# Two-layer trunk with gated convolutions and two kinds of local attention

A Trainium2 kernel in Tile, and a series of changes to it. Each change is traced through the code, then its result is given.

The kernel runs two layers over a 1024 by 2048 activation held transposed, in four chunks of 512 columns. A list of jobs drives `pe`: each job multiplies one weight tile, split into high and low parts, with one or two placed chunks, and calls `point` after every eight matmuls. `point` advances Python generators: `evs` empties PSUM, `units` runs attention blocks popped from `waiting`, `bg` stages and places chunks, and `taps` feeds convolution steps to `dve`. Intermediate Q, K, V, gate, bias and result arrays go through DRAM tiles on the `sp` queue. Under `tc.manual_schedule()` each engine follows the order in which this code emits its instructions, while semaphores and tile slots order the engines against each other.

## The inputs

The reference program's inputs, by name, type and shape:

~~~text
x: float32 [1, 2048, 1024]
norm_g: float32 [2, 1024]
w_in: float32 [2, 1024, 3584]
w_out: float32 [2, 1024, 1024]
conv_a_w: float32 [2, 31, 256]
conv_a_b: float32 [2, 256]
ln_a_g: float32 [2, 256]
ln_a_b: float32 [2, 256]
conv_b_w: float32 [2, 3, 256]
swa_sink: float32 [2, 4]
na_rpb: float32 [2, 4, 15, 31]
final_norm_g: float32 [1024]
~~~

## The kernel

This version passes the check below.

~~~python
from contextlib import ExitStack, contextmanager
import concourse.bass as bass
from concourse import mybir
from concourse.masks import make_identity
from concourse._compat import with_exitstack
F32 = mybir.dt.float32
I32 = mybir.dt.int32
F32R = mybir.dt.float32r
AF = mybir.ActivationFunctionType
ALU = mybir.AluOpType
PSUM = bass.MemoryType.PSUM
DRAM = bass.MemoryType.DRAM
DEPTH = 2
SEQ = 2048
DM = 1024
P = 128
KT = DM // P
CH = 512
NCH = SEQ // CH
NET = 28
EPS = 1e-6
BIG = 1e30
DROWS = [(0, 12), (4, 16), (12, 16), (20, 12)]
DCOLS = [(0, 24), (8, 32), (24, 32), (40, 24)]
ROW_M0 = [4, 0, 0, 0]
COL_M0 = [8, 0, 0, 0]
RPW = 47
RPR = 24
TYP = [0, 1, 1, 2]
def window(i, j):
    R, C = DROWS[i][1], DCOLS[j][1]
    return (15, 5, C) if (R, C) == (16, 24) else (R, 4, C)
def mask_layout():
    offs, tot = {}, 0
    for ti, i in enumerate((0, 1, 3)):
        for tj, j in enumerate((0, 1, 3)):
            n = window(i, j)[0] * DCOLS[j][1]
            offs[(ti, tj)] = (tot, n, i, j)
            tot += n
    return offs, tot
MOFF, MTOT = mask_layout()
PG, PAW, PBW, PAB, PLG, PLB = 0, 8, 70, 76, 78, 80
NPAR = 82
GW = 30 + CH + 15
TB, TH, XTB, GA, GB = 6, 2, 4, 4, 4
QSB, PRB, PTB = 2, 3, 2
GRP = 8
RU, RD = 3, 3
PF, UNITS, SPACING = 7, 4, 5
PF_LATE, UNITS_LATE, SPACING_LATE = 4, 5, 3
LEAD = 0.0
KSB, VTB, WB = 3, 3, 3
E_A_U, E_A_V, E_A_Z = 0, 2, 4
E_B_B, E_B_C, E_B_X, E_B_Z = 6, 8, 10, 12
E_C_Q, E_C_K, E_C_V, E_C_Z = 14, 16, 17, 18
E_D_Q, E_D_K, E_D_V, E_D_Z = 20, 22, 24, 26
@with_exitstack
def trunk(ctx, tc, xT, w_in, w_out, par, sink, rpb, fg, trig, cmask, dmask, out):
    nc = tc.nc
    pe, act, dve, pool, sp = nc.tensor, nc.scalar, nc.vector, nc.gpsimd, nc.sync
    def mkpool(name, bufs=1, **kw):
        return ctx.enter_context(tc.tile_pool(name=name, bufs=bufs, **kw))
    const = mkpool("const")
    slot = mkpool("slot")
    wp = mkpool("wp")
    gp = mkpool("gp")
    ap_ = mkpool("attn")
    dr = mkpool("dr", space=DRAM)
    ps = mkpool("ps", space=PSUM)
    uid = [0]
    def T(pool_, shape, dt, tag, bufs, name=None):
        uid[0] += 1
        return pool_.tile(shape, dt, tag=tag, bufs=bufs, name=f"{name or tag}_{uid[0]}")
    def f(ap):
        return ap.bitcast(F32)
    @contextmanager
    def prio(d):
        tc.cur_priority += d
        yield
        tc.cur_priority -= d
    def cs(c):
        return slice(c * CH, (c + 1) * CH)
    def xrows(src, k, c):
        return src[2 * k * P:(2 * k + 2) * P, cs(c)].rearrange("(k p) t -> p k t", p=P)
    from collections import deque
    clk = {"pe": 0.0, "dve": 0.0}
    class Counted:
        def __init__(self, eng):
            self.eng = eng
        def __getattr__(self, name):
            fn = getattr(self.eng, name)
            def call(*a, **kw):
                out = kw.get("out")
                n = 1
                if out is not None:
                    for step in out.ap[1:]:
                        n *= step[1]
                clk["dve"] = max(clk["dve"], clk["pe"] - 1.0) + 0.12 + n * 1.15e-3
                return fn(*a, **kw)
            return call
    dve = Counted(dve)
    def mm(out, lhsT, rhs, start, stop, cost):
        pe.matmul(out=out, lhsT=lhsT, rhs=rhs, start=start, stop=stop)
        clk["pe"] += cost
    par_t = [const.tile([P, NPAR], F32, name=f"par{l}") for l in range(DEPTH)]
    ident = const.tile([P, P], F32, name="ident")
    ones = const.tile([P, P], F32, name="ones")
    cm = const.tile([P, 3 * P], F32, name="cm")
    fg_t = const.tile([P, KT], F32, name="fg_t")
    RC = [const.tile([P, 4 * NCH], F32, name=f"rc{l}") for l in range(DEPTH + 1)]
    def dram(name, shape, dt=F32):
        return dr.tile(shape, dt, name=name)
    LP = []
    for l in range(DEPTH):
        L = {"par": par_t[l]}
        L["aw"] = L["par"][:, PAW:PAW + 62]
        L["bw"] = L["par"][:, PBW:PBW + 6]
        for nm, w in (("lbh", 2), ("lbq", 2), ("sink", 4), ("nsink", 4)):
            L[nm] = const.tile([P, w], F32, name=f"{nm}{l}")
        L["KD"] = [dram(f"KD{l}_{p}", [2, P, SEQ]) for p in range(2)]
        L["QD"] = [dram(f"QD{l}_{p}", [2, 64, SEQ // P, 2 * P]) for p in range(2)]
        L["KC"] = [dram(f"KC{l}", [2, P, SEQ])]
        L["QC"] = [dram(f"QC{l}_{p}", [2, 64, SEQ // P, 2 * P]) for p in range(2)]
        L["VC"] = dram(f"VC{l}", [P, 2, SEQ // P, P])
        L["VD"] = [dram(f"VD{l}_{p}", [64, 32, 2 * P]) for p in range(2)]
        L["G"] = [dram(f"G{l}_{e}", [P, SEQ]) for e in range(8)]
        L["Y"] = [dram(f"Y{l}_{e}", [P, 2, SEQ]) for e in range(4)]
        L["X"] = dram(f"X{l}", [DM, SEQ])
        L["rep"] = dram(f"rep{l}", [P, 4 * RPR * RPW])
        L["bias"] = dram(f"bias{l}", [4, P, MTOT])
        LP.append(L)
    evs, bg, units, taps = [], [], [], deque()
    waiting, done = deque(), set()
    gap = [0]
    pace = {"spacing": SPACING, "units": UNITS, "pf": PF}
    def advance(lst):
        for g in list(lst):
            if next(g, "end") == "end":
                lst.remove(g)
    def point():
        advance(evs)
        advance(units)
        gap[0] += 1
        if waiting and gap[0] >= pace["spacing"] and len(units) < pace["units"] and waiting[0][0]() :
            gap[0] = 0
            g = waiting.popleft()[1]()
            units.append(g)
            next(g)
        advance(bg)
        while taps and clk["dve"] < clk["pe"] + LEAD:
            if next(taps[0], "end") == "end":
                taps.popleft()
    def idle_until(cond):
        n = 0
        while not cond():
            point()
            clk["pe"] += 1.8
            n += 1
            assert n < 4000, "nothing more happens"
    def hold(n):
        for _ in range(n):
            yield
    def split(src, hi, lo, eng=None):
        act.copy(out=hi, in_=src)
        (eng or dve).tensor_tensor(out=lo, in0=src, in1=f(hi), op=ALU.subtract)
    def pairs(pool_, dt, tag, nb, n=4):
        ts = [T(pool_, [P, 2, CH], dt, tag, nb) for _ in range(n)]
        return [t[:, i] for t in ts for i in range(2)]
    def new_slot(s):
        return (pairs(slot, F32R, f"s{s}h", 4), pairs(slot, F32R, f"s{s}l", 4))
    def whole(v, k):
        a = v[k]
        return bass.AP(tensor=a.tensor, offset=a.offset, ap=[a.ap[0], [CH, 2], [1, CH]])
    def rsqrt_cols(r, v, dim):
        sh = v.shape
        t = T(gp, [P, 4], F32, "rn", 4)[:sh[0], :sh[1]]
        x = T(gp, [P, 4], F32, "rn", 4)[:sh[0], :sh[1]]
        dve.tensor_scalar(out=x, in0=v, scalar1=1.0 / dim, scalar2=EPS, op0=ALU.mult, op1=ALU.add)
        dve.tensor_scalar(out=t.bitcast(I32), in0=x.bitcast(I32), scalar1=1, scalar2=None,
                          op0=ALU.logical_shift_right)
        dve.tensor_scalar(out=r.bitcast(I32), in0=t.bitcast(I32), scalar1=-1, scalar2=0x5F3759DF,
                          op0=ALU.mult, op1=ALU.add)
        for i in range(3):
            dve.scalar_tensor_tensor(out=t, in0=r, scalar=0.25 ** i, in1=r, op0=ALU.mult, op1=ALU.mult)
            dve.tensor_tensor(out=t, in0=t, in1=x, op=ALU.mult)
            dve.scalar_tensor_tensor(out=r, in0=t, scalar=-3.0, in1=r, op0=ALU.add, op1=ALU.mult)
        dve.tensor_scalar(out=r, in0=r, scalar1=-0.125, scalar2=None, op0=ALU.mult)
    def col_sums(ps_, x, n):
        for b in range(0, n, P):
            m = min(P, n - b)
            mm(ps_[:m, b // P:b // P + 1], x[:, b:b + m], ones[:, 0:1], True, True, 0.1)
    def spread(r, n):
        rb = T(ps, [P, CH], F32, "s", 2, "rb")
        for b in range(0, n, P):
            m = min(P, n - b)
            mm(rb[:, b:b + m], r[:m, b // P:b // P + 1].broadcast_to([m, P]), ident[:m, :m], True, True, 0.12)
        return rb
    def rstd_steps(l, c, acc, key):
        pt = T(ps, [P, CH], F32, "s", 2, "cs")
        col_sums(pt, acc, CH)
        yield
        rsqrt_cols(RC[l][:, 4 * c:4 * c + 4], pt[:, 0:4], DM)
        done.add(key)
    def load_x(l, c, split_rows=False):
        src = xT if l == 0 else LP[l - 1]["X"]
        xts = []
        for k in range(KT // 2):
            t = T(gp, [P, 2, CH], F32, "xt", XTB)
            sp.dma_start(out=t, in_=xrows(src, k, c))
            xts += [t[:, 0], t[:, 1]]
        return xts
    def stat_steps(c, xts):
        acc = T(gp, [P, CH], F32, "t", TB, "acc")
        for k in range(KT):
            if k == 0:
                act.activation(out=acc, in_=xts[k], func=AF.Square)
            else:
                sq = T(gp, [P, CH], F32, "t", TB, "sq")
                act.activation(out=sq, in_=xts[k], func=AF.Square)
                (dve if c == 0 else pool).tensor_tensor(out=acc, in0=acc, in1=sq, op=ALU.add)
            if k % 2:
                yield
        yield from rstd_steps(0, c, acc, ("rc", 0, c))
    def stat_stream(c):
        xts = load_x(0, c)
        yield from hold(8)
        yield from stat_steps(c, xts)
    staged = {}
    def scale_steps(l, c, xts, per=2):
        rb = spread(RC[l][:, 4 * c:4 * c + 4], CH)
        yield
        rs = T(gp, [P, CH], F32, "t", TB, "rs")
        act.copy(out=rs, in_=rb)
        yield
        for k in range(KT):
            dve.scalar_tensor_tensor(out=xts[k], in0=xts[k], scalar=LP[l]["par"][:, PG + k:PG + k + 1], in1=rs,
                                     op0=ALU.mult, op1=ALU.mult)
            if k % per == per - 1:
                yield
        staged[(l, c)] = xts
    def stage_steps(l, c):
        while ("rc", l, c) not in done:
            yield
        xts = load_x(l, c)
        yield from hold(3)
        yield from scale_steps(l, c, xts)
    acts = {}
    def place_steps(l, c, s):
        while (l, c) not in staged:
            yield
        xts = staged.pop((l, c))
        hi, lo = new_slot(s)
        for k in range(KT):
            split(xts[k], hi[k], lo[k], pool if k % 2 else dve)
            if k % 2:
                yield
        acts[(l, c)] = (hi, lo)
    def place_y_steps(l, c, s):
        hi, lo = new_slot(s)
        for e in range(0, KT, 2):
            sp.dma_start(out=whole([f(x) for x in lo], e), in_=LP[l]["Y"][e // 2][:, :, cs(c)])
        yield from hold(2)
        for e in range(KT):
            split(f(lo[e]), hi[e], lo[e], pool if e % 2 else dve)
            if e % 2:
                yield
        acts[("y", l, c)] = (hi, lo)
    def put_k(dst, c, hl):
        sp.dma_start(out=dst[:, :, cs(c)].rearrange("s r t -> r s t"), in_=f(hl))
    def put_q(dst, c, hl):
        sp.dma_start(out=dst[:, :, 4 * c:4 * c + 4].rearrange("h r b x -> (h r) b x"),
                     in_=f(hl).rearrange("p b s q -> p b (s q)"))
    def ev_dk(l, p, c, pt):
        hl = T(gp, [P, 2, CH], F32R, "t2", TH)
        split(pt, hl[:, 0], hl[:, 1])
        yield
        put_k(LP[l]["KD"][p], c, hl)
    def ev_dq(l, p, c, pt):
        hl = T(gp, [P, 4, 2, P], F32R, "t2", TH)
        t = hl[:, :, 1]
        act.activation(out=f(t).rearrange("p j (a b) -> p a j b", a=8), func=AF.Copy, scale=-0.125,
                       in_=pt.rearrange("p (a j b) -> p a j b", j=4, a=8))
        split(f(t), hl[:, :, 0], t)
        yield
        put_q(LP[l]["QD"][p], c, hl)
    trigs = {}
    def load_trig(c):
        trigs[c] = T(gp, [P, 2, CH], F32, "xt", XTB, "trig")
        sp.dma_start(out=trigs[c], in_=trig[:, :, cs(c)])
    def ev_rope(l, kind, p, c, pt):
        sc = -0.125 if kind == "q" else 1.0
        hl = T(gp, [P, 4, 2, P], F32R, "t2", TH, "rhl")
        s0, s1 = (hl[:, :, 0], hl[:, :, 1]) if kind == "q" else (hl[:, 0:2], hl[:, 2:4])
        if kind == "k":
            s0, s1 = (x.rearrange("p a b t -> p (a b) t") for x in (s0, s1))
        raw, sw = f(s0), f(s1)
        blk = lambda x: x.rearrange("p (b t) -> p b t", t=P)
        tr = trigs[c]
        for q in range(4):
            o = q ^ 1
            act.activation(out=sw[32 * q:32 * q + 32], in_=blk(pt[32 * o:32 * o + 32]), func=AF.Copy, scale=sc)
        dve.scalar_tensor_tensor(out=raw, in0=blk(pt), scalar=sc, in1=blk(tr[:, 0]), op0=ALU.mult, op1=ALU.mult)
        pool.tensor_tensor(out=sw, in0=sw, in1=blk(tr[:, 1]), op=ALU.mult)
        yield
        yield
        dve.tensor_tensor(out=raw, in0=raw, in1=sw, op=ALU.add)
        split(raw, s1, s0)
        yield
        if kind == "q":
            put_q(LP[l]["QC"][p], c, hl)
        else:
            put_k(LP[l]["KC"][0], c, hl.rearrange("p (s a) b t -> p s (a b t)", s=2))
    def turned(pt):
        vt = T(gp, [P, CH], F32, "t", TB, "vt")
        act.copy(out=vt, in_=pt)
        yield
        tp = T(ps, [P, CH], F32, "pt", 2, "tv")
        for b in range(4):
            pe.transpose(out=tp[:, b * P:(b + 1) * P], in_=vt[:, b * P:(b + 1) * P], identity=ident)
        yield
        return tp
    def ev_vc(l, c, pt):
        tp = yield from turned(pt)
        hv = T(gp, [P, 8 * P], F32R, "t2", TH, "hv")
        hvv = hv.rearrange("t (g b s e) -> t b g s e", g=2, s=2, e=64)
        split(tp.rearrange("t (b g e) -> t b g e", g=2, e=64), hvv[:, :, :, 0, :], hvv[:, :, :, 1, :])
        yield
        sp.dma_start(out=LP[l]["VC"][:, :, 4 * c:4 * c + 4].rearrange("t g b x -> t g (b x)"),
                     in_=f(hv).rearrange("t (g y) -> t g y", g=2))
    def ev_vd(l, p, c, pt):
        tp = yield from turned(pt)
        hv = T(gp, [P, 4, 2, 2, 64], F32R, "t2", TH, "hv")
        split(tp.rearrange("t (b h e) -> t b h e", h=2, e=64), hv[:, :, :, 0, :], hv[:, :, :, 1, :])
        yield
        dst = LP[l]["VD"][p][:, 8 * c:8 * c + 8].rearrange("w (b a) x -> a w b x", a=2)
        for a in range(2):
            sp.dma_start(out=dst[a], in_=f(hv)[64 * a:64 * a + 64].rearrange("t b h s e -> t b (h s e)"))
    def tanh_half(pt):
        th = T(gp, [P, CH], F32, "t", TB, "th")
        act.activation(out=th, in_=pt, func=AF.Tanh, scale=0.5)
        return th
    def gate(pt):
        th = tanh_half(pt)
        g2 = T(gp, [P, CH], F32, "t", TB, "g2")
        dve.scalar_tensor_tensor(out=g2, in0=th, scalar=1.0, in1=pt, op0=ALU.add, op1=ALU.mult)
        return g2
    def ev_z(l, e, c, pt):
        g2 = gate(pt)
        yield
        sp.dma_start(out=LP[l]["G"][e][:, cs(c)], in_=g2)
    held, accs, gprev = {}, {}, {}
    def ev_av(l, e, c, pt):
        held[("th", e, c)] = tanh_half(pt)
        yield
    def ev_au(l, e, c, pt):
        L = LP[l]
        g = T(gp, [P, GW], F32, "gA", GA)
        if c == 0:
            dve.memset(g[:, 0:30], 0.0)
        else:
            dve.tensor_copy(out=g[:, 0:30], in_=gprev[(l, e)])
        if c == NCH - 1:
            dve.memset(g[:, 30 + CH:], 0.0)
        dve.scalar_tensor_tensor(out=g[:, 30:30 + CH], in0=held.pop(("th", e, c)), scalar=1.0, in1=pt,
                                 op0=ALU.add, op1=ALU.mult)
        if c < NCH - 1:
            gp_ = T(gp, [P, 30], F32, f"gp{e}", 2)
            dve.tensor_copy(out=gp_, in_=g[:, CH:CH + 30])
            gprev[(l, e)] = gp_
        taps.append(tap_steps(l, e, c, g))
        yield
    def tap_steps(l, e, c, g):
        L = LP[l]
        w = L["aw"]
        n = CH + (15 if c == NCH - 1 else 0)
        a = T(gp, [P, CH + 15], F32, "accA", 4)
        dve.tensor_scalar(out=a[:, :n], in0=g[:, 0:n], scalar1=w[:, e * 31:e * 31 + 1],
                          scalar2=L["par"][:, PAB + e:PAB + e + 1], op0=ALU.mult, op1=ALU.add)
        yield
        for k in range(1, 31):
            dve.scalar_tensor_tensor(out=a[:, :n], in0=g[:, k:k + n], scalar=w[:, e * 31 + k:e * 31 + k + 1],
                                     in1=a[:, :n], op0=ALU.mult, op1=ALU.add)
            yield
        accs[(l, e, c)] = a
        if (l, 0, c) in accs and (l, 1, c) in accs:
            bg.append(ln_steps(l, c))
    def ln_steps(l, c):
        while ("az", l, c) not in done:
            yield
        a = [accs.pop((l, e, c)) for e in range(2)]
        yield from conv_ln(l, c * CH - 15, CH, [x[:, :CH] for x in a])
        if c == NCH - 1:
            yield from conv_ln(l, SEQ - 15, 15, [x[:, CH:CH + 15] for x in a])
        done.add(("yA", l, c))
    def conv_ln(l, t0, n, a):
        L = LP[l]
        s = T(gp, [P, CH], F32, "t", TB, "lns")
        pool.tensor_tensor(out=s[:, :n], in0=a[0], in1=a[1], op=ALU.add)
        yield
        yield
        pm = T(ps, [P, CH], F32, "s", 2, "lnm")
        mm(pm[:, :n], ones, s[:, :n], True, True, 0.9)
        yield
        for e in range(2):
            dve.scalar_tensor_tensor(out=a[e], in0=pm[:, :n], scalar=-1.0 / 256, in1=a[e], op0=ALU.mult, op1=ALU.add)
        yield
        s2 = T(gp, [P, CH], F32, "t", TB, "lns2")
        s3 = s
        act.activation(out=s2[:, :n], in_=a[0], func=AF.Square)
        act.activation(out=s3[:, :n], in_=a[1], func=AF.Square)
        yield
        pool.tensor_tensor(out=s2[:, :n], in0=s2[:, :n], in1=s3[:, :n], op=ALU.add)
        yield
        yield
        pv = T(ps, [P, CH], F32, "s", 2, "lnv")
        col_sums(pv, s2, n)
        yield
        nb = (n + P - 1) // P
        m = min(n, P)
        r = T(gp, [P, 4], F32, "rl", 2)
        rsqrt_cols(r[:m, :nb], pv[:m, :nb], 256)
        yield
        yield
        rb = spread(r, n)
        yield
        for e in range(2):
            dve.scalar_tensor_tensor(out=a[e], in0=a[e], scalar=L["par"][:, PLG + e:PLG + e + 1], in1=rb[:, :n],
                                     op0=ALU.mult, op1=ALU.mult)
        yield
        v0 = max(0, -t0)
        for e in range(2):
            g2 = T(gp, [P, CH], F32, "t", TB, "ga")
            sp.dma_start(out=g2[:, v0:n], in_=L["G"][e][:, t0 + v0:t0 + n])
            th = s2
            act.activation(out=th[:, :n], in_=a[e], func=AF.Tanh, scale=0.5, bias=L["lbh"][:, e:e + 1])
            tb = T(gp, [P, CH], F32, "t", TB, "lntb")
            act.activation(out=tb[:, :n], in_=a[e], func=AF.Identity, bias=L["lbq"][:, e:e + 1], scale=0.25)
            yield
            dve.scalar_tensor_tensor(out=tb[:, :n], in0=th[:, :n], scalar=1.0, in1=tb[:, :n], op0=ALU.add, op1=ALU.mult)
            yield
            pool.tensor_tensor(out=tb[:, v0:n], in0=tb[:, v0:n], in1=g2[:, v0:n], op=ALU.mult)
            yield
            yield
            sp.dma_start(out=L["Y"][0][:, e, t0 + v0:t0 + n], in_=tb[:, v0:n])
    bprev = {}
    def ev_bc(l, e, c, pt):
        t = T(gp, [P, CH], F32, "t", TB, "bc")
        act.copy(out=t, in_=pt)
        held[("bc", e, c)] = t
        yield
    def ev_bx(l, e, c, pt):
        cx = T(gp, [P, CH + 3], F32, "gB", GB, "cx")
        if c == 0:
            dve.memset(cx[:, 0:2], 0.0)
        else:
            dve.tensor_copy(out=cx[:, 0:2], in_=bprev[(l, e)][:, 0:2])
        if c == NCH - 1:
            dve.memset(cx[:, CH + 2:CH + 3], 0.0)
        dve.tensor_tensor(out=cx[:, 2:2 + CH], in0=pt, in1=held.pop(("bc", e, c)), op=ALU.mult)
        if c < NCH - 1:
            bp = T(gp, [P, 3], F32, f"bp{e}", 2)
            dve.tensor_copy(out=bp[:, 0:2], in_=cx[:, CH:CH + 2])
            bprev[(l, e)] = bp
        held[("cx", e, c)] = cx
        yield
    def ev_bz(l, e, c, pt):
        held[("bz", e, c)] = gate(pt)
        yield
    def ev_bb(l, e, c, pt):
        L = LP[l]
        bgt = T(gp, [P, CH + 3], F32, "gB", GB, "bg")
        if c == 0:
            dve.memset(bgt[:, 0:1], 0.0)
        else:
            dve.tensor_copy(out=bgt[:, 0:1], in_=bprev[(l, e, "g")])
        dve.tensor_tensor(out=bgt[:, 1:1 + CH], in0=pt, in1=held.pop(("bz", e, c)), op=ALU.mult)
        if c < NCH - 1:
            bp = T(gp, [P, 1], F32, f"bpg{e}", 2)
            dve.tensor_copy(out=bp, in_=bgt[:, CH:CH + 1])
            bprev[(l, e, "g")] = bp
        n = CH + (1 if c == NCH - 1 else 0)
        cx = held.pop(("cx", e, c))
        w = L["bw"]
        a = T(gp, [P, CH + 3], F32, "gB", GB, "accB")
        dve.tensor_scalar(out=a[:, :n], in0=cx[:, 0:n], scalar1=w[:, e * 3:e * 3 + 1], scalar2=None, op0=ALU.mult)
        for k in (1, 2):
            dve.scalar_tensor_tensor(out=a[:, :n], in0=cx[:, k:k + n], scalar=w[:, e * 3 + k:e * 3 + k + 1],
                                     in1=a[:, :n], op0=ALU.mult, op1=ALU.add)
        yield
        pool.tensor_tensor(out=a[:, :n], in0=a[:, :n], in1=bgt[:, :n], op=ALU.mult)
        yield
        t0 = c * CH - 1
        v0 = max(0, -t0)
        sp.dma_start(out=L["Y"][1][:, e, t0 + v0:t0 + n], in_=a[:, v0:n])
        yield
        done.add(("yB", l, e, c))
    def softmax(S, t, add, mn, sm, init):
        dve.tensor_tensor_reduce(out=t, in0=S, in1=add, scale=1.0, scalar=init,
                                 op0=ALU.add, op1=ALU.min, accum_out=mn)
    def load_q(q, c, b):
        qs = T(ap_, [P, 4, P], F32R, "qs", QSB)
        for d in range(2):
            sp.dma_start(out=f(qs)[64 * d:64 * d + 64].rearrange("r (h s) t -> r h (s t)", h=2),
                         in_=q[:, :, 4 * c + b].rearrange("h r x -> r h x"))
        return qs
    ctxs = {}
    def ctx_d(l, i, p):
        L = LP[l]
        r0, nr = DROWS[i]
        ks = []
        for hh in range(2):
            k = T(ap_, [P, 2 * CH], F32, "ks", KSB).bitcast(F32R)
            sp.dma_start(out=f(k)[:, :nr * 64], in_=L["KD"][p][:, 64 * hh:64 * hh + 64, r0 * 64:(r0 + nr) * 64])
            ks.append(k)
        g = T(ap_, [P, CH], F32, "ag", 2)
        sp.dma_start(out=g, in_=L["G"][6 + p][:, cs(i)])
        return ks, g
    def ctx_c(l, c, g):
        L = LP[l]
        b0, b1 = max(0, 4 * c - 1), min(SEQ // P, 4 * c + 5)
        ks = T(ap_, [P, 2 * CH], F32, "ks", KSB).bitcast(F32R)
        sp.dma_start(out=f(ks)[:, :(b1 - b0) * P], in_=L["KC"][0][:, 64 * g:64 * g + 64, b0 * P:b1 * P])
        v = T(ap_, [P, 6, P], F32R, "vt", VTB)
        sp.dma_start(out=f(v)[:, :b1 - b0], in_=L["VC"][:, g, b0:b1])
        gt = T(ap_, [P, CH], F32, "ag", 2)
        sp.dma_start(out=gt, in_=L["G"][4 + g][:, cs(c)])
        return ks, v, gt
    def unit(l, kind, c, p, j):
        L = LP[l]
        if kind == "d":
            if j == 0:
                ctxs["d"] = ctx_d(l, c, p)
            kss, g = ctxs["d"]
            r0 = DROWS[c][0]
            c0 = DCOLS[j][0]
            R, rr, C = window(c, j)
            nk, kw, n = R // rr, rr * C, R * C
            o = MOFF[(TYP[c], TYP[j])][0]
            qs = load_q(L["QD"][p], c, j)
            t = T(ap_, [P, 2, CH], F32, "prob", PRB)
            sp.dma_start(out=t[:, :, :n], in_=L["bias"][2 * p:2 * p + 2, :, o:o + n].rearrange("h q n -> q h n"))
            yield from hold(pace["pf"] - 2)
            v = T(ap_, [P, 4, 2 * P], F32R, "vt", VTB)
            sp.dma_start(out=f(v)[:kw, :nk], in_=L["VD"][p][c0:c0 + C, r0:r0 + R].rearrange(
                "w (r g) x -> r w (g x)", r=rr))
            yield from hold(2)
        else:
            if j == 0:
                ctxs["c"] = ctx_c(l, c, p)
            ks, v, g = ctxs["c"]
            b0 = max(0, 4 * c - 1)
            b = 4 * c + j
            k0, k1 = max(0, b - 1), min(SEQ // P, b + 2)
            nk, kw, n = k1 - k0, P, (k1 - k0) * P
            m0 = (k0 - b + 1) * P
            qs = load_q(L["QC"][p], c, j)
            yield from hold(pace["pf"])
            t = T(ap_, [P, 2, CH], F32, "prob", PRB)
        mn = T(ap_, [P, 2], F32, "mn", 4)
        sm = T(ap_, [P, 2], F32, "sm", 4)
        Ss = []
        for hh in range(2):
            S = T(ps, [P, CH], F32, "s", 2)
            for s in range(2):
                if kind == "d":
                    Sv = S[:, :n].rearrange("q (g r c) -> q g r c", r=rr, c=C)
                    kv = kss[hh][:, :R * 64].rearrange("e (r g w) -> e g r w", r=rr, w=64)[:, :, :, c0:c0 + C]
                else:
                    Sv, kv = S[:, :n], ks[:, (k0 - b0) * P:(k1 - b0) * P]
                mm(Sv, qs[:, 2 * hh + s, :], kv, s == 0, s == 1, 0.19)
            Ss.append(S)
        yield
        for hh in range(2):
            if kind == "d":
                softmax(Ss[hh][:, :n], t[:, hh, :n], t[:, hh, :n], mn[:, hh:hh + 1], sm, 3e38)
            else:
                softmax(Ss[hh][:, :n], t[:, hh, :n], cm[:, m0:m0 + n], mn[:, hh:hh + 1], sm,
                        L["nsink"][:, 2 * p + hh:2 * p + hh + 1])
        if kind == "c":
            es = T(ap_, [P, 2], F32, "es", 4)
            dve.tensor_tensor(out=es, in0=mn, in1=L["sink"][:, 2 * p:2 * p + 2], op=ALU.add)
        yield
        for hh in range(2):
            act.activation(out=t[:, hh, :n], in_=t[:, hh, :n], func=AF.Exp, bias=mn[:, hh:hh + 1], scale=-1.0,
                           accum_out=sm[:, hh:hh + 1])
        if kind == "c":
            act.activation(out=es, in_=es, func=AF.Exp)
        yield
        if kind == "c":
            dve.tensor_tensor(out=sm, in0=sm, in1=es, op=ALU.add)
        dve.reciprocal(out=sm, in_=sm)
        for hh in range(2):
            act.activation(out=t[:, hh, :n], in_=t[:, hh, :n], func=AF.Copy, scale=sm[:, hh:hh + 1])
        yield
        yield
        tps = []
        for q0 in range(0, nk, 2):
            nb = min(2, nk - q0)
            tp = T(ps, [P, 2, 2, P], F32, "pt", 2)
            for b_ in range(nb):
                for hh in range(2):
                    kb = q0 + b_
                    pe.transpose(out=tp[:kw, b_, hh, :], in_=t[:, hh, kb * kw:(kb + 1) * kw], identity=ident)
                    clk["pe"] += 0.09
            tps.append((tp, nb))
        yield
        tiles = []
        for tp, nb in tps:
            pt = T(ap_, [P, 4, 2, P], F32R, "pth", PTB)
            src = tp.rearrange("k b h q -> k (b h) q")[:kw, :2 * nb]
            split(src, pt[:kw, :2 * nb, 0, :], pt[:kw, :2 * nb, 1, :])
            for b_ in range(nb):
                tiles.append([pt[:kw, 2 * b_ + hh].rearrange("k s q -> k (s q)") for hh in range(2)])
        yield
        yield
        O = T(ps, [P, 2, 2, P], F32, "o", 1)
        for hh in range(2):
            for kb in range(nk):
                vv = v[:kw, kb, P * hh:P * hh + P] if kind == "d" else v[:, k0 - b0 + kb, :]
                mm(O[:, hh].rearrange("e s q -> e (s q)"), vv, tiles[kb][hh], kb == 0, kb == nk - 1, 0.126)
        yield
        u = T(ap_, [64, 2, P], F32, "ou", 1)
        y = T(ap_, [P, P], F32, "oy", 1)
        act.copy(out=u, in_=O[64:128, :, 0, :])
        dve.tensor_tensor(out=u, in0=O[0:64, :, 0, :], in1=u, op=ALU.add)
        for hh in range(2):
            dve.tensor_tensor(out=y[64 * hh:64 * hh + 64], in0=O[0:64, hh, 1, :], in1=u[:, hh], op=ALU.add)
        yield
        if kind == "d":
            w = g.rearrange("e (a w) -> e a w", w=64)[:, :, 16 * j:16 * j + 16]
            yv = y.rearrange("e (a b) -> e a b", b=16)
        else:
            w, yv = g[:, j * P:(j + 1) * P], y
        dve.scalar_tensor_tensor(out=w, in0=yv, scalar=0.5, in1=w, op0=ALU.mult, op1=ALU.mult)
        yield
        if j == 3:
            yield
            sp.dma_start(out=L["Y"][3 if kind == "d" else 2][:, p, cs(c)], in_=g)
        done.add((kind, l, c, p, j))
    def add_units(l, kind, c, ready):
        built = ("bias", 0 if (l, c) == (0, 0) else 1)
        for p in range(2):
            for j in range(4):
                waiting.append((lambda: ready in done and built in done, lambda p=p, j=j: unit(l, kind, c, p, j)))
    def bias_steps(l):
        L = LP[l]
        W = 4 * RPR * RPW
        sp.dma_start(out=L["rep"], in_=rpb[l:l + 1, :].broadcast_to([P, W]))
        yield from hold(4)
        n = 15 * RPW + 32
        Ms = []
        for h in range(4):
            M = T(ap_, [P, 2 * CH], F32, "ks", KSB, "bm") if h < 3 else T(ap_, [P, 2 * CH], F32, "vt", VTB, "bm")
            base = L["rep"][0:1, :]
            src = bass.AP(tensor=base.tensor, offset=base.offset + h * RPR * RPW + 7 * RPW + 15,
                          ap=[[16 * W - RPW, 8], [W - 1, 16], [1, n]])
            sp.dma_start(out=M[:, :n], in_=src)
            Ms.append(M[:, :16 * RPW].rearrange("p (r c) -> p r c", c=RPW))
        for (o, sz, i, j) in MOFF.values():
            R, rr, C = window(i, j)
            mk = T(ap_, [P, CH], F32, "pth", PTB, "bmk")
            sp.dma_start(out=mk[:, :sz], in_=dmask[:, o:o + sz])
            r0, c0 = ROW_M0[i], COL_M0[j]
            mkv = mk[:, :sz].rearrange("p (g r c) -> p g r c", r=rr, c=C)
            yield
            yield
            for p in range(2):
                t = T(ap_, [P, 2, CH], F32, "prob", PRB, "bmo")
                for hh in range(2):
                    pool.tensor_tensor(out=t[:, hh, :sz].rearrange("p (g r c) -> p g r c", r=rr, c=C), in0=mkv,
                                       in1=Ms[2 * p + hh][:, r0:r0 + R, c0:c0 + C].rearrange(
                                           "p (r g) c -> p g r c", r=rr), op=ALU.subtract)
                yield
                sp.dma_start(out=L["bias"][2 * p:2 * p + 2, :, o:o + sz].rearrange("h q n -> q h n"), in_=t[:, :, :sz])
        done.add(("bias", l))
    stat = {}
    def xo_tile(l, c, dt):
        src = xT if l == 0 else LP[l - 1]["X"]
        if l == DEPTH - 1:
            if c % 2 == 0:
                if dt % 2 == 0:
                    held["xx"] = T(gp, [P, 2, CH], F32, "xt", XTB, "xf")
                    sp.dma_start(out=held["xx"], in_=xrows(src, dt // 2, c))
                return held["xx"][:, dt % 2]
            x = (T(gp, [P, GW], F32, "gA", GA, "xf") if dt >= 4 else T(gp, [P, CH + 3], F32, "gB", GB, "xf"))[:, :CH]
        else:
            x = T(gp, [P, CH + 3], F32, "gB", GB, "xo")[:, :CH]
        sp.dma_start(out=x, in_=src[dt * P:(dt + 1) * P, cs(c)])
        return x
    xos = {}
    def ev_out(l, dt, c, pt):
        x = xos[(l, c, dt)]
        dve.tensor_tensor(out=x, in0=x, in1=pt, op=ALU.add)
        yield
        if l < DEPTH - 1:
            sp.dma_start(out=LP[l]["X"][dt * P:(dt + 1) * P, cs(c)], in_=x)
        if dt == 0:
            acc = stat[(l, c)] = T(gp, [P, CH], F32, "sa", 1, "acc")
            act.activation(out=acc, in_=x, func=AF.Square)
        else:
            acc = stat[(l, c)]
            sq = T(gp, [P, CH], F32, "t", TB, "sq")
            act.activation(out=sq, in_=x, func=AF.Square)
            dve.tensor_tensor(out=acc, in0=acc, in1=sq, op=ALU.add)
        if dt == KT - 1:
            yield
            yield from rstd_steps(l + 1, c, acc, ("rc", l + 1, c))
            if l == DEPTH - 1:
                yield
                rb = spread(RC[l + 1][:, 4 * c:4 * c + 4], CH)
                yield
                rs = T(gp, [P, CH], F32, "t", TB, "rs")
                act.copy(out=rs, in_=rb)
                yield
                for k in range(KT):
                    xk = xos[(l, c, k)]
                    dve.scalar_tensor_tensor(out=xk, in0=xk, scalar=fg_t[:, k:k + 1], in1=rs, op0=ALU.mult, op1=ALU.mult)
                    sp.dma_start(out=out[k * P:(k + 1) * P, cs(c)], in_=xk)
                    if k % 2:
                        yield
    def load_w(job):
        raw = job["raw"] = T(wp, [P, KT, P], F32, "wraw", 2)
        sp.dma_start(out=raw, in_=job["src"])
    def split_w(job, hf):
        ws = job.setdefault("ws", [])
        ws.append((T(wp, [P, 4, P], F32R, "whi", WB), T(wp, [P, 4, P], F32R, "wlo", WB)))
        split(job["raw"][:, hf * 4:hf * 4 + 4, :], ws[hf][0], ws[hf][1], pool)
    jobs = []
    def job(src, keys, ev, pre=None, post=None):
        jobs.append({"src": src, "keys": keys, "ev": ev, "pre": pre, "post": post})
    def run(j):
        jb = jobs[j]
        nxt = jobs[j + 1:j + 3]
        if jb["pre"]:
            jb["pre"]()
        idle_until(lambda: all(k in acts for k in jb["keys"]))
        pts = [T(ps, [P, CH], F32, "mm", 3) for _ in jb["keys"]]
        seq = []
        for hf in range(2):
            for k_, pt in zip(jb["keys"], pts):
                a = acts[k_]
                for k in range(4):
                    for wi, ai in ((0, 0), (0, 1), (1, 0)):
                        seq.append((k_, pt, hf, wi, k, a[ai][4 * hf + k]))
        n = dict.fromkeys(jb["keys"], 0)
        work = [lambda: len(nxt) > 1 and load_w(nxt[1]), lambda: nxt and split_w(nxt[0], 0),
                lambda: nxt and split_w(nxt[0], 1)]
        step = 1 if len(pts) == 1 else 2
        for i, (k_, pt, hf, wi, k, rhs) in enumerate(seq):
            mm(pt, jb["ws"][hf][wi][:, k, :], rhs, n[k_] == 0, n[k_] == 3 * KT - 1, 0.228)
            n[k_] += 1
            if i % GRP == GRP - 1:
                g = i // GRP
                point()
                if g % step == 0 and g // step < 3:
                    work[g // step]()
                for k2, p2 in zip(jb["keys"], pts):
                    if n.get(k2) == 3 * KT:
                        n[k2] = -1
                        evs.append(jb["ev"](k2[-1], p2))
        if jb["post"]:
            jb["post"]()
    def wtile(l, et):
        return w_in[l, et]
    def in_jobs(l, half):
        A, B = ((0, 1), (2, 3))[half]
        D = [(E_D_K, lambda p: lambda c, pt: ev_dk(l, p, c, pt)),
             (E_D_V, lambda p: lambda c, pt: ev_vd(l, p, c, pt)),
             (E_D_Q, lambda p: lambda c, pt: ev_dq(l, p, c, pt)),
             (E_D_Z, lambda p: lambda c, pt: ev_z(l, 6 + p, c, pt))]
        lst = [(et + p, ev(p), None) for et, ev in D for p in range(2)]
        C = [(E_C_K, lambda c, pt: ev_rope(l, "k", 0, c, pt), lambda: [load_trig(c) for c in (A, B)]),
             (E_C_V, lambda c, pt: ev_vc(l, c, pt), None),
             (E_C_Q, lambda c, pt: ev_rope(l, "q", 0, c, pt), None),
             (E_C_Q + 1, lambda c, pt: ev_rope(l, "q", 1, c, pt), None),
             (E_C_Z, lambda c, pt: ev_z(l, 4, c, pt), None),
             (E_C_Z + 1, lambda c, pt: ev_z(l, 5, c, pt), None)]
        Aa = []
        for e in range(2):
            Aa += [(E_A_V + e, lambda c, pt, e=e: ev_av(l, e, c, pt), None),
                   (E_A_U + e, lambda c, pt, e=e: ev_au(l, e, c, pt), None)]
        for e in range(2):
            Aa.append((E_A_Z + e, lambda c, pt, e=e: ev_z(l, e, c, pt), None))
        Bb = []
        for e in range(2):
            Bb += [(E_B_C + e, lambda c, pt, e=e: ev_bc(l, e, c, pt), None),
                   (E_B_X + e, lambda c, pt, e=e: ev_bx(l, e, c, pt), None),
                   (E_B_Z + e, lambda c, pt, e=e: ev_bz(l, e, c, pt), None),
                   (E_B_B + e, lambda c, pt, e=e: ev_bb(l, e, c, pt), None)]
        if half == 0:
            order = lst + C + Aa + Bb
            marks = {7: ("qd", l, 0), 13: ("qc", l, 0), 19: [("az", l, 0), ("az", l, 1)]}
        else:
            order = lst + Aa + C + Bb
            marks = {7: ("qd", l, 1), 13: [("az", l, 2), ("az", l, 3)], 19: ("qc", l, 1)}
        def mark(i):
            ks = marks[i] if isinstance(marks[i], list) else [marks[i]]
            def late():
                yield from hold(8)
                for k in ks:
                    done.add(k)
            bg.append(late())
        N = len(order)
        def emit(i, keys, last):
            et, ev, pre = order[i]
            job(wtile(l, et), keys, ev, pre if keys[0][-1] == A or len(keys) == 2 else None,
                (lambda: mark(i)) if last and i in marks else None)
        for i in range(RU):
            emit(i, [(l, A)], False)
        for i in range(RU):
            emit(i, [(l, B)], True)
        for i in range(RU, N - RD):
            emit(i, [(l, A), (l, B)], True)
        for i in range(N - RD, N):
            emit(i, [(l, A)], False)
        first = len(jobs) - 1
        for i in range(N - RD, N):
            emit(i, [(l, B)], True)
        return first, len(jobs) - 1
    def out_jobs(l, half):
        ends = []
        for c in ((0, 1), (2, 3))[half]:
            for dt in range(KT):
                def pre(dt=dt, c=c):
                    if l == DEPTH - 1 and c % 2:
                        idle_until(lambda: not taps)
                    def get():
                        if dt == 0:
                            yield from hold(2)
                        for d in ((0, 1, 2) if dt == 0 else (dt + 2,)):
                            if d < KT:
                                xos[(l, c, d)] = xo_tile(l, c, d)
                    bg.append(get())
                job(w_out[l, dt], [("y", l, c)], lambda c_, pt, dt=dt: ev_out(l, dt, c_, pt), pre, None)
            ends.append(len(jobs) - 1)
        return ends
    def y_ready(l, c):
        need = [(k, l, c, p, j) for k in "dc" for p in range(2) for j in range(4)]
        for cc in {c, min(c + 1, NCH - 1)}:
            need += [("yA", l, cc)] + [("yB", l, e, cc) for e in range(2)]
        return all(k in done for k in need)
    def then(i, *gens):
        old = jobs[i]["post"]
        def post():
            if old:
                old()
            for g in gens:
                bg.append(g())
        jobs[i]["post"] = post
    def y_place(l, c, s):
        def g():
            while not y_ready(l, c):
                yield
            yield from hold(2)
            yield from place_y_steps(l, c, s)
        return g
    i00 = in_jobs(0, 0)
    i01 = in_jobs(0, 1)
    o00 = out_jobs(0, 0)
    i10 = in_jobs(1, 0)
    o01 = out_jobs(0, 1)
    i11 = in_jobs(1, 1)
    o10 = out_jobs(1, 0)
    o11 = out_jobs(1, 1)
    def after_trig(l, c):
        return lambda: stage_steps(l, c)
    pl = lambda l, c, s: (lambda: place_steps(l, c, s))
    then(i00[0] - 8, lambda: stage_steps(0, 2))
    then(i00[0], pl(0, 2, 0), lambda: stage_steps(0, 3))
    then(i00[1], pl(0, 3, 1))
    for l, (ia, oa) in ((0, (i01, o00)), (1, (i11, o10))):
        then(ia[0], y_place(l, 0, 0))
        then(ia[1], y_place(l, 1, 1))
    then(o00[0], lambda: stage_steps(1, 0), pl(1, 0, 0))
    then(o00[1], lambda: stage_steps(1, 1), pl(1, 1, 1))
    then(i10[0], y_place(0, 2, 0))
    then(i10[1], y_place(0, 3, 1))
    then(o01[0], lambda: stage_steps(1, 2), pl(1, 2, 0))
    then(o01[1], lambda: stage_steps(1, 3), pl(1, 3, 1))
    then(o10[0], y_place(1, 2, 0))
    then(o10[1], y_place(1, 3, 1))
    def late():
        pace.update(spacing=SPACING_LATE, units=UNITS_LATE, pf=PF_LATE)
        return
        yield
    then(i10[1], late)
    for l in range(DEPTH):
        add_units(l, "d", 0, ("qd", l, 0))
        add_units(l, "c", 0, ("qc", l, 0))
        if l == 0:
            waiting.append((lambda: not units, lambda: bias_steps(1)))
        for kind, c in (("d", 1), ("d", 2), ("c", 1), ("c", 2), ("d", 3), ("c", 3)):
            add_units(l, kind, c, ("q" + kind, l, 1))
    with tc.manual_schedule():
        x0 = load_x(0, 0)
        sp.dma_start(out=par_t[0], in_=par[0])
        load_w(jobs[0])
        x1 = []
        for k in range(4):
            t = (T(ap_, [P, 2, CH], F32, "prob", PRB) if k < PRB else
                 T(ap_, [P, 2 * CH], F32, "ks", KSB).rearrange("p (k t) -> p k t", k=2))
            sp.dma_start(out=t, in_=xrows(xT, k, 1))
            x1 += [t[:, 0], t[:, 1]]
        load_w(jobs[1])
        make_identity(nc, ident)
        dve.memset(ones, 1.0)
        for g in (stat_steps(0, x0),):
            for _ in g:
                pass
        for hf in range(2):
            split_w(jobs[0], hf)
        for _ in scale_steps(0, 0, x0):
            pass
        for _ in place_steps(0, 0, 0):
            pass
        def second():
            yield from stat_steps(1, x1)
            yield from scale_steps(0, 1, x1)
            yield from place_steps(0, 1, 1)
        def consts():
            yield from hold(3)
            sp.dma_start(out=cm, in_=cmask)
            sp.dma_start(out=fg_t, in_=fg)
            for l, L in enumerate(LP):
                if l > 0:
                    sp.dma_start(out=L["par"], in_=par[l])
                sp.dma_start(out=L["sink"], in_=sink[l:l + 1, :].broadcast_to([P, 4]))
            yield from hold(6)
            for l, L in enumerate(LP):
                w = L["par"][:, PAW:PBW + 6]
                dve.tensor_scalar(out=w, in0=w, scalar1=0.5, scalar2=None, op0=ALU.mult)
                dve.tensor_scalar(out=L["lbh"], in0=L["par"][:, PLB:PLB + 2], scalar1=0.5, scalar2=None, op0=ALU.mult)
                dve.tensor_scalar(out=L["lbq"], in0=L["par"][:, PLB:PLB + 2], scalar1=0.25, scalar2=None, op0=ALU.mult)
                dve.tensor_scalar(out=L["nsink"], in0=L["sink"], scalar1=-1.0, scalar2=None, op0=ALU.mult)
        def early():
            while (0, 1) not in acts:
                yield
            yield from bias_steps(0)
        def stats23():
            while (0, 1) not in acts:
                yield
            yield from stat_stream(2)
            yield from stat_stream(3)
        bg.extend([second(), consts(), early(), stats23()])
        for j in range(len(jobs)):
            run(j)
        idle_until(lambda: not (evs or units or bg or taps or waiting))
def _constants():
    import numpy as np
    inv = (10000.0 ** (-np.arange(0, 64, 2, dtype=np.float64) / 64)).astype(np.float32)
    ang = np.arange(SEQ, dtype=np.float32)[None, :] * inv[:, None]
    c, s = np.cos(ang).astype(np.float32), np.sin(ang).astype(np.float32)
    cos = np.ascontiguousarray(np.tile(c, (4, 1)))
    sin = np.ascontiguousarray(np.concatenate([-s, s, -s, s], 0))
    q = np.arange(P)[:, None]
    k = np.arange(3 * P)[None, :] - P
    cmask = np.where(np.abs(k - q) <= P, 0.0, BIG).astype(np.float32)
    dmask = np.zeros((P, MTOT), np.float32)
    a, b = np.arange(P) // 16, np.arange(P) % 16
    for (o, n, i, j) in MOFF.values():
        kr0, kc0 = DROWS[i][0], DCOLS[j][0]
        R, rr, C = window(i, j)
        qr, qc = 8 * i + a, 16 * j + b
        r0, c0 = np.clip(qr - 4, 0, 24), np.clip(qc - 8, 0, 48)
        kr, kc = kr0 + np.arange(R), kc0 + np.arange(C)
        rok = (kr[None] >= r0[:, None]) & (kr[None] < r0[:, None] + 8)
        cok = (kc[None] >= c0[:, None]) & (kc[None] < c0[:, None] + 16)
        ok = rok[:, :, None] & cok[:, None, :]
        m = np.where(ok, 0.0, BIG).reshape(P, rr, R // rr, C)
        dmask[:, o:o + n] = m.transpose(0, 2, 1, 3).reshape(P, n)
    return np.ascontiguousarray(np.stack([cos, sin], 1)), cmask, dmask
def kernel(**inputs):
    import numpy as np
    import concourse.bacc as _bacc
    import concourse.tile as _tile
    from concourse.bass_utils import run_bass_kernel_spmd as _run
    g = {k: np.asarray(v) for k, v in inputs.items()}
    def vec(a):
        return a.reshape(DEPTH, -1, P).transpose(0, 2, 1)
    def taps(a):
        return a.reshape(DEPTH, a.shape[1], 2, P).transpose(0, 3, 2, 1).reshape(DEPTH, P, -1)
    par = np.concatenate([vec(g["norm_g"]), taps(g["conv_a_w"]), taps(g["conv_b_w"]), vec(g["conv_a_b"]),
                          vec(g["ln_a_g"]), vec(g["ln_a_b"])], axis=2)
    rpb = np.zeros((DEPTH, 4, RPR, RPW), g["na_rpb"].dtype)
    rpb[:, :, 4:19, 8:39] = g["na_rpb"]
    trig, cmask, dmask = _constants()
    ins = [
        ("xT", g["x"][0].T),
        ("w_in", g["w_in"].reshape(DEPTH, KT, P, NET, P).transpose(0, 3, 2, 1, 4)),
        ("w_out", g["w_out"].reshape(DEPTH, KT, P, KT, P).transpose(0, 3, 2, 1, 4)),
        ("par", par),
        ("sink", g["swa_sink"]),
        ("rpb", rpb.reshape(DEPTH, -1)),
        ("fg", g["final_norm_g"].reshape(KT, P).T),
        ("trig", trig), ("cmask", cmask), ("dmask", dmask),
    ]
    nc = _bacc.Bacc("TRN2", target_bir_lowering=False, num_devices=1)
    arrays, args = {}, []
    for name, a in ins:
        a = np.ascontiguousarray(a)
        arrays[f"in_{name}_dram"] = a
        args.append(nc.dram_tensor(f"in_{name}_dram", a.shape, mybir.dt.from_np(a.dtype), kind="ExternalInput").ap())
    args.append(nc.dram_tensor("out_0_dram", (DM, SEQ), F32, kind="ExternalOutput").ap())
    with _tile.TileContext(nc, schedule_with_timeline_sim=True) as tc:
        trunk(tc, *args)
    r = _run(nc, [arrays], core_ids=[0])
    return np.ascontiguousarray(r.results[0]["out_0_dram"].T).reshape(1, SEQ, DM)
~~~

## The check

Each version is built for the chip and then run in the instruction-level simulator with its race detector on. The run must end, and the outputs must be finite and agree with the reference within bounds. A version can fail by a data race (a PSUM bank conflict among them), a semaphore race, a deadlock, NaN or inf, wrong values, a read of memory that it has not written, or a refusal by the build. The simulator fills memory that was never written with NaN and refuses most reads of bytes that still belong to an earlier tile. Tile gives a tile its slot at its first write; tiles of one tag take their slots in the order in which the code first writes them, while other ready work may be reordered; a deadlock over slots is found when the kernel is built.

## Change 1, to the kernel above

~~~diff
--- before.py
+++ after.py
@@ -47,8 +47,9 @@
 GRP = 8
 RU, RD = 3, 3
 PF, UNITS, SPACING = 7, 4, 5
-PF_LATE, UNITS_LATE, SPACING_LATE = 4, 5, 3
+PF_LATE, UNITS_LATE, SPACING_LATE = 3, 6, 2
 LEAD = 0.0
+DBG = 1
 KSB, VTB, WB = 3, 3, 3
 E_A_U, E_A_V, E_A_Z = 0, 2, 4
 E_B_B, E_B_C, E_B_X, E_B_Z = 6, 8, 10, 12
@@ -130,7 +131,7 @@
         L["bias"] = dram(f"bias{l}", [4, P, MTOT])
         LP.append(L)
     evs, bg, units, taps = [], [], [], deque()
-    waiting, done = deque(), set()
+    waiting, done = [], set()
     gap = [0]
     pace = {"spacing": SPACING, "units": UNITS, "pf": PF}
     def advance(lst):
@@ -141,11 +142,15 @@
         advance(evs)
         advance(units)
         gap[0] += 1
-        if waiting and gap[0] >= pace["spacing"] and len(units) < pace["units"] and waiting[0][0]() :
-            gap[0] = 0
-            g = waiting.popleft()[1]()
-            units.append(g)
-            next(g)
+        if waiting and gap[0] >= pace["spacing"] and len(units) < pace["units"]:
+            group = next((w for w in waiting if w[0]()), None)
+            if group:
+                gap[0] = 0
+                g = group[1].popleft()()
+                if not group[1]:
+                    waiting.remove(group)
+                units.append(g)
+                next(g)
         advance(bg)
         while taps and clk["dve"] < clk["pe"] + LEAD:
             if next(taps[0], "end") == "end":
@@ -640,8 +645,8 @@
     def add_units(l, kind, c, ready):
         built = ("bias", 0 if (l, c) == (0, 0) else 1)
         for p in range(2):
-            for j in range(4):
-                waiting.append((lambda: ready in done and built in done, lambda p=p, j=j: unit(l, kind, c, p, j)))
+            waiting.append((lambda: ready in done and built in done,
+                            deque(lambda p=p, j=j: unit(l, kind, c, p, j) for j in range(4))))
     def bias_steps(l):
         L = LP[l]
         W = 4 * RPR * RPW
@@ -733,6 +738,7 @@
         nxt = jobs[j + 1:j + 3]
         if jb["pre"]:
             jb["pre"]()
+        if DBG: print(j, jb["keys"], "pe %.0f dve %.0f" % (clk["pe"], clk["dve"]), "taps", len(taps), "accs", list(accs), "units", len(units), "waiting", len(waiting), "evs", len(evs), "bg", [g.__name__ for g in bg])
         idle_until(lambda: all(k in acts for k in jb["keys"]))
         pts = [T(ps, [P, CH], F32, "mm", 3) for _ in jb["keys"]]
         seq = []
@@ -888,9 +894,10 @@
         add_units(l, "d", 0, ("qd", l, 0))
         add_units(l, "c", 0, ("qc", l, 0))
         if l == 0:
-            waiting.append((lambda: not units, lambda: bias_steps(1)))
-        for kind, c in (("d", 1), ("d", 2), ("c", 1), ("c", 2), ("d", 3), ("c", 3)):
-            add_units(l, kind, c, ("q" + kind, l, 1))
+            waiting.append((lambda: not units, deque([lambda: bias_steps(1)])))
+        for c in (1, 2, 3):
+            add_units(l, "d", c, ("qd", l, 1))
+            add_units(l, "c", c, ("qc", l, 1))
     with tc.manual_schedule():
         x0 = load_x(0, 0)
         sp.dma_start(out=par_t[0], in_=par[0])
~~~

The change turns `waiting` into a list of four-unit groups from which `point` takes the first ready one, interleaves the "d" and "c" groups by chunk, tightens the late pacing and adds a debug print. Two things are to be checked: whether `bias_steps(1)`, gated by `not units`, starts only when no other holder needs its `ks` and `vt` slots, and whether each unit reads the `ctxs` entry its own group loaded.

`point` now takes the first ready group, and the entry for `bias_steps(1)` is ready whenever `units` is empty. Jobs 0 to 2 make three calls of `point` each. At the fifth call `gap[0]` is 5, no "qd" or "qc" key exists, and `bias_steps(1)` starts. After `hold(4)`, at call 9, `sp` receives three `ks` loads, a `vt` load and the first `mk` load. One of the three `ks` slots still holds the fourth `x1` tile, so the third `ks` load stops `sp` with the mask behind it.

That slot is freed by `place_steps(0, 1, 1)`, whose read of `xts[7]` goes to `pool` at call 15. At call 11 `pool` received the bias subtraction that needs the mask, and the Trainium skill, "PSUM — Partial Sum Buffer", calls the GpSimd queue strict FIFO. The load waits for the `x1` slot, the slot for the `pool` read, the read for the subtraction, the subtraction for the mask, the mask for the load. `prob` is also full of `x1` tiles, but the missing mask stops the subtraction first.

No `unit` has started, so `ctxs` is still empty.

Verdict: it deadlocks.

Result: the version deadlocked.

~~~text
DeadlockException: Deadlock detected!
Tile bm_69_431 (needed by I-432, InstDMACopy from kernel.py::662) is waiting for a slot of tag 'ks' of pool 'attn' (bufs=3); all of that tag's slots are held by bm_67_427, bm_68_429, ks_9_161.
Tile whi_100_554 (needed by I-556, InstTensorCopy from kernel.py::169) is waiting for a slot of tag 'whi' of pool 'wp' (bufs=3); all of that tag's slots are held by whi_65_415, whi_72_439, whi_97_539.
If the tiles on a line above must be live at the same time, raise bufs= for their tag or give some of them another tag.
  line 1011, in kernel: with _tile.TileContext(nc, schedule_with_timeline_sim=True) as tc:
~~~

## Change 2, to the kernel above

~~~diff
--- before.py
+++ after.py
@@ -46,8 +46,7 @@
 QSB, PRB, PTB = 2, 3, 2
 GRP = 8
 RU, RD = 3, 3
-PF, UNITS, SPACING = 7, 4, 5
-PF_LATE, UNITS_LATE, SPACING_LATE = 4, 5, 3
+PF, UNITS, SPACING, SPACING_LATE = 7, 4, 5, 4
 LEAD = 0.0
 KSB, VTB, WB = 3, 3, 3
 E_A_U, E_A_V, E_A_Z = 0, 2, 4
@@ -132,7 +131,7 @@
     evs, bg, units, taps = [], [], [], deque()
     waiting, done = deque(), set()
     gap = [0]
-    pace = {"spacing": SPACING, "units": UNITS, "pf": PF}
+    spacing = [SPACING]
     def advance(lst):
         for g in list(lst):
             if next(g, "end") == "end":
@@ -141,7 +140,7 @@
         advance(evs)
         advance(units)
         gap[0] += 1
-        if waiting and gap[0] >= pace["spacing"] and len(units) < pace["units"] and waiting[0][0]() :
+        if waiting and gap[0] >= spacing[0] and len(units) < UNITS and waiting[0][0]() :
             gap[0] = 0
             g = waiting.popleft()[1]()
             units.append(g)
@@ -539,7 +538,7 @@
             qs = load_q(L["QD"][p], c, j)
             t = T(ap_, [P, 2, CH], F32, "prob", PRB)
             sp.dma_start(out=t[:, :, :n], in_=L["bias"][2 * p:2 * p + 2, :, o:o + n].rearrange("h q n -> q h n"))
-            yield from hold(pace["pf"] - 2)
+            yield from hold(PF - 2)
             v = T(ap_, [P, 4, 2 * P], F32R, "vt", VTB)
             sp.dma_start(out=f(v)[:kw, :nk], in_=L["VD"][p][c0:c0 + C, r0:r0 + R].rearrange(
                 "w (r g) x -> r w (g x)", r=rr))
@@ -554,7 +553,7 @@
             nk, kw, n = k1 - k0, P, (k1 - k0) * P
             m0 = (k0 - b + 1) * P
             qs = load_q(L["QC"][p], c, j)
-            yield from hold(pace["pf"])
+            yield from hold(PF)
             t = T(ap_, [P, 2, CH], F32, "prob", PRB)
         mn = T(ap_, [P, 2], F32, "mn", 4)
         sm = T(ap_, [P, 2], F32, "sm", 4)
@@ -879,18 +878,21 @@
     then(o01[1], lambda: stage_steps(1, 3), pl(1, 3, 1))
     then(o10[0], y_place(1, 2, 0))
     then(o10[1], y_place(1, 3, 1))
-    def late():
-        pace.update(spacing=SPACING_LATE, units=UNITS_LATE, pf=PF_LATE)
-        return
-        yield
-    then(i10[1], late)
+    def pace(i, n):
+        def g():
+            spacing[0] = n
+            return
+            yield
+        then(i, g)
+    pace(i10[1], SPACING_LATE)
     for l in range(DEPTH):
         add_units(l, "d", 0, ("qd", l, 0))
         add_units(l, "c", 0, ("qc", l, 0))
         if l == 0:
             waiting.append((lambda: not units, lambda: bias_steps(1)))
-        for kind, c in (("d", 1), ("d", 2), ("c", 1), ("c", 2), ("d", 3), ("c", 3)):
-            add_units(l, kind, c, ("q" + kind, l, 1))
+        for c in (1, 2, 3):
+            add_units(l, "d", c, ("qd", l, 1))
+            add_units(l, "c", c, ("qc", l, 1))
     with tc.manual_schedule():
         x0 = load_x(0, 0)
         sp.dma_start(out=par_t[0], in_=par[0])
~~~

The change replaces the `pace` dictionary with a `spacing` list, keeps `PF` and `UNITS` constant, sets the late spacing to 4, and queues the "d" and "c" units alternately by chunk. Two things are to be checked: whether every `idle_until` can finish when the head of `waiting` needs `("qc", l, 1)`, and whether the `ks`, `vt` and `ag` slots are released in time across each "d"/"c" switch.

`("qc", l, 1)` is added after `hold(8)` behind order index 19 of `in_jobs(l, 1)`. Five double jobs of six points and six single jobs of three follow, 48 points, before any job needs `("y", l, 1)`. `o01`, listed before `i11`, needs only layer 0's entries, which stand ahead of layer 1's. No unit tests a key and each ends within 19 advances, so `not units` comes true and every `idle_until` finishes.

With `UNITS` 4, the unit four places back has ended when one starts. At a switch to "c", the two `ks` claims take tiles of "d" p=0 and p=1; at a switch back they take "d" p=1 and "c" p=0. Each last reader is at least five units back. `ag` has two slots, and the group two back stored its tile in its j=3 unit, also five back.

The p=0 "c" tile in `vt` follows the "d" unit three back, or at spacing 4 sometimes the one four back, which has ended. At spacing 5 the `O` matmuls of the unit three back, 15 advances in, are issued by `advance(units)` in the same point. At spacing 4 they follow within three points and need only loads `sp` already issued.

Verdict: it passes the check.

Result: the version passed the check.

## Change 3, on top of change 2

~~~diff
--- before.py
+++ after.py
@@ -681,7 +681,7 @@
                     held["xx"] = T(gp, [P, 2, CH], F32, "xt", XTB, "xf")
                     sp.dma_start(out=held["xx"], in_=xrows(src, dt // 2, c))
                 return held["xx"][:, dt % 2]
-            x = (T(gp, [P, GW], F32, "gA", GA, "xf") if dt >= 4 else T(gp, [P, CH + 3], F32, "gB", GB, "xf"))[:, :CH]
+            x = (T(gp, [P, CH + 15], F32, "accA", 4, "xf") if dt >= 4 else T(gp, [P, CH + 3], F32, "gB", GB, "xf"))[:, :CH]
         else:
             x = T(gp, [P, CH + 3], F32, "gB", GB, "xo")[:, :CH]
         sp.dma_start(out=x, in_=src[dt * P:(dt + 1) * P, cs(c)])
@@ -821,15 +821,9 @@
         for c in ((0, 1), (2, 3))[half]:
             for dt in range(KT):
                 def pre(dt=dt, c=c):
-                    if l == DEPTH - 1 and c % 2:
-                        idle_until(lambda: not taps)
-                    def get():
-                        if dt == 0:
-                            yield from hold(2)
-                        for d in ((0, 1, 2) if dt == 0 else (dt + 2,)):
-                            if d < KT:
-                                xos[(l, c, d)] = xo_tile(l, c, d)
-                    bg.append(get())
+                    for d in ((0, 1, 2) if dt == 0 else (dt + 2,)):
+                        if d < KT:
+                            xos[(l, c, d)] = xo_tile(l, c, d)
                 job(w_out[l, dt], [("y", l, c)], lambda c_, pt, dt=dt: ev_out(l, dt, c_, pt), pre, None)
             ends.append(len(jobs) - 1)
         return ends
~~~

The change moves the last layer's odd-chunk `xf` tiles with `dt >= 4` from `gA` to `accA`, and makes `pre` call `xo_tile` directly, without the background generator or the wait on `taps`. Two things are to be checked: whether `accA` slots remain obtainable for any `tap_steps` still pending, and whether `gB` slots remain obtainable for the last `ev_bb` once `pre` has loaded its tiles.

`xo_tile` takes `accA` only for `l == DEPTH - 1`, odd `c` and `dt >= 4`. With the wait on `taps` gone, no line keeps those claims for chunk 1 behind a pending `tap_steps` of chunk 3. That branch belongs to layer 1, however; layer 0's output jobs are listed earlier and take the `else` branch, on `gB`.

The last job of `in_jobs(0, 1)` computes order index 27 for chunk 3. Its `ev_bb(0, 1, 3)` is appended after that job's last `point`, so it first advances in the following job, the first output job. `run` calls `pre` before any `point`, and `xo_tile` issues three loads, for `d` 0, 1 and 2, each into a `gB` slot. The fourth slot holds `cx` of e=1, chunk 3.

`ev_bb` then copies into `bgt[:, 0:1]` on `dve`, which needs a fifth of four slots. `cx` is last read by the multiplies into `a` further down the same `ev_bb`; the three loaded tiles are read by the add in `ev_out`. Both are later `dve` work, and the Trainium skill, "PSUM — Partial Sum Buffer", calls that queue strict FIFO. Copy, slots and reads wait in a circle.

Verdict: it deadlocks.

Result: the version deadlocked.

~~~text
DeadlockException: Deadlock detected!
Tile bg_1326_6940 (needed by I-6941, InstTensorCopy from kernel.py::98) is waiting for a slot of tag 'gB' of pool 'gp' (bufs=4); all of that tag's slots are held by cx_1291_6776, xo_1322_6925, xo_1323_6927, xo_1324_6929.
If the tiles on a line above must be live at the same time, raise bufs= for their tag or give some of them another tag.
  line 1000, in kernel: with _tile.TileContext(nc, schedule_with_timeline_sim=True) as tc:
~~~

## Change 4, on top of change 2

~~~diff
--- before.py
+++ after.py
@@ -637,10 +637,9 @@
             sp.dma_start(out=L["Y"][3 if kind == "d" else 2][:, p, cs(c)], in_=g)
         done.add((kind, l, c, p, j))
     def add_units(l, kind, c, ready):
-        built = ("bias", 0 if (l, c) == (0, 0) else 1)
         for p in range(2):
             for j in range(4):
-                waiting.append((lambda: ready in done and built in done, lambda p=p, j=j: unit(l, kind, c, p, j)))
+                waiting.append((lambda: ready in done, lambda p=p, j=j: unit(l, kind, c, p, j)))
     def bias_steps(l):
         L = LP[l]
         W = 4 * RPR * RPW
~~~

The change removes the `built` condition from `add_units`, so a unit waits only for its `ready` key and its place in `waiting`. Two things are to be checked: whether every "d" unit's load from `L["bias"]` is issued after `bias_steps` has written that region, and whether `bias_steps` has issued its last reads of its `ks` and `vt` tiles before units claim those slots.

A layer's "d" units read only that layer's `L["bias"]`. `bias_steps(0)` starts at call 16 of `point`, when `(0, 1)` is placed. `hold(4)` and nine masks of four calls each bring its last store to call 56. Job 10 ends at call 55, and `late` adds `("qd", 0, 0)` at call 64, so the first unit starts at call 65. Layer 1's units stand behind the `bias_steps(1)` entry and need `("qd", 1, 0)`, which comes from jobs after `o00`. Every load is therefore issued after the stores.

For the slots, the last subtraction of `bias_steps(0)` is emitted at call 55, ten before the first `ctx_d`. The eight "d" units start from 65 to 100 and the eight "c" units from 105 to 140; the last ends at 159. There `not units` is true and `bias_steps(1)` starts, claiming `ks` and `vt` at 163 and emitting its last subtraction at 198.

The next entry needs `("qd", 0, 1)`. Its job, number 44, ends at call 223, and the key is added at 232. The reads of `Ms` precede that claim by more than thirty calls.

Verdict: it passes the check.

Result: the version passed the check.

## Change 5, on top of change 4

~~~diff
--- before.py
+++ after.py
@@ -656,7 +656,7 @@
             Ms.append(M[:, :16 * RPW].rearrange("p (r c) -> p r c", c=RPW))
         for (o, sz, i, j) in MOFF.values():
             R, rr, C = window(i, j)
-            mk = T(ap_, [P, CH], F32, "pth", PTB, "bmk")
+            mk = T(ap_, [P, CH], F32, "mk", 1, "bmk")
             sp.dma_start(out=mk[:, :sz], in_=dmask[:, o:o + sz])
             r0, c0 = ROW_M0[i], COL_M0[j]
             mkv = mk[:, :sz].rearrange("p (g r c) -> p g r c", r=rr, c=C)
~~~

The change gives the mask tile in `bias_steps` its own tag `mk` with one buffer, in place of a slot of `pth`. Two things are to be checked: whether SBUF has room for the added `mk` slot beside all other pools, and whether each mask load into the single `mk` buffer waits only on `pool` subtractions that can finish without a later `sp` transfer.

Per partition `const` takes 3.7 KiB, `slot` 64, `wp` 20 and `gp` 64.1. In `attn`, `qs` and `ag` take 4 each, `ks`, `vt` and `prob` 12 each, `pth` 8, and the small tags 1.9, which makes 53.9. The new `mk` tile is 512 fp32 values, 2 KiB, so `attn` becomes 55.9 and the total 207.6 KiB. The Trainium skill, "SBUF — State Buffer", gives 224 KiB less 16 KiB of scratch, 208. The pools fit.

A mask is loaded, its `pool` subtractions are emitted two and three calls later, and the next mask load comes at the fourth. All these reads thus precede the load that reuses `mk`. A subtraction reads `mk` and `Ms`, loaded earlier on `sp`, and writes a `prob` tile. The store of each `prob` tile is put on `sp` before the next tile's subtractions are emitted, so its slot waits only for work emitted earlier.

No unit competes for `prob`. `bias_steps(0)` ends at call 56 and the first unit starts at 65; `bias_steps(1)` starts with `units` empty at 159 and ends at 199, before `("qd", 0, 1)` at 232. Every wait points backwards.

Verdict: it passes the check.

Result: the version passed the check.
